# A change to a kernel

A Trainium2 kernel in raw Bass for eight cores. Each change is traced through the code before it is run; then its result is given, and at the end why.

## The inputs

From the reference program:

~~~python
D_MODEL = 1024
BATCH = 8
SEQ = 8192
DEPTH = 1
DEC_BATCH = 16
DEC_SEQ = 32
PAST_LEN = 4096
CHUNK = 64
N_META = 16
CONV_DIM = D_MODEL // 2
CONV_W = 3
N_HEADS = 8
N_KV_HEADS = 2
HEAD_DIM = 64
GROUP = N_HEADS // N_KV_HEADS
Q_DIM = N_HEADS * HEAD_DIM
KV_DIM = N_KV_HEADS * HEAD_DIM
MIX_DIM = CONV_DIM + Q_DIM
IN_DIM = 3 * CONV_DIM + Q_DIM + 2 * KV_DIM
WINDOW = 128
WIN_CHUNKS = WINDOW // CHUNK
N_BUCKETS = 32
MAX_DISTANCE = 128
D_FF = 4 * D_MODEL
EPS = 1e-6
SPLITS = [CONV_DIM, 2 * CONV_DIM, 3 * CONV_DIM, 3 * CONV_DIM + Q_DIM, 3 * CONV_DIM + Q_DIM + KV_DIM]
kernel_name = "hybrid_conv_swa_sink_stream_step"
def setup_inputs(seed: int = 0) -> dict:
    key = jax.random.key(seed)
    ks = jax.random.split(key, 20)
    n_win = min(WINDOW, PAST_LEN)
    f32 = jnp.float32
    nrm = lambda k, s, sc: jax.random.normal(k, s, f32) * sc
    gain = lambda k, s: 1.0 + 0.02 * jax.random.normal(k, s, f32)
    return {
        "x_prompt": nrm(ks[0], (BATCH, SEQ, D_MODEL), 1.0),
        "x_sample": nrm(ks[1], (DEC_BATCH, DEC_SEQ, D_MODEL), 1.0),
        "cache_k": nrm(ks[2], (DEPTH, DEC_BATCH, n_win, N_KV_HEADS, HEAD_DIM), 1.0),
        "cache_v": nrm(ks[3], (DEPTH, DEC_BATCH, n_win, N_KV_HEADS, HEAD_DIM), 1.0),
        "cache_meta_k": nrm(ks[4], (DEPTH, DEC_BATCH, N_META, N_KV_HEADS, HEAD_DIM), 1.0),
        "cache_meta_v": nrm(ks[5], (DEPTH, DEC_BATCH, N_META, N_KV_HEADS, HEAD_DIM), 1.0),
        "state_conv": nrm(ks[6], (DEPTH, DEC_BATCH, CONV_W - 1, CONV_DIM), 1.0),
        "meta_tokens": nrm(ks[7], (N_META, D_MODEL), 1.0),
        "norm_mix": gain(ks[8], (DEPTH, D_MODEL)),
        "w_in": nrm(ks[9], (DEPTH, D_MODEL, IN_DIM), D_MODEL ** -0.5),
        "conv_w": nrm(ks[10], (DEPTH, CONV_W, CONV_DIM), CONV_W ** -0.5),
        "attn_sinks": nrm(ks[11], (DEPTH, N_HEADS), 0.5),
        "rel_bias_table": nrm(ks[12], (N_BUCKETS, N_HEADS), 0.2),
        "norm_conv_out": gain(ks[13], (DEPTH, CONV_DIM)),
        "norm_attn_out": gain(ks[14], (DEPTH, Q_DIM)),
        "w_out": nrm(ks[15], (DEPTH, MIX_DIM, D_MODEL), MIX_DIM ** -0.5),
        "norm_mlp": gain(ks[16], (DEPTH, D_MODEL)),
        "w_up": nrm(ks[17], (DEPTH, D_MODEL, D_FF), D_MODEL ** -0.5),
        "w_down": nrm(ks[18], (DEPTH, D_FF, D_MODEL), D_FF ** -0.5),
        "norm_final": gain(ks[19], (D_MODEL,)),
    }
~~~

## The kernel

This version passes the check below. Parts that the changes do not touch are left out, as marked.

~~~python
import contextlib
import math
import numpy as np
import concourse.bass as bass
import concourse.mybir as mybir
from concourse.bass_utils import run_bass_kernel_spmd
F32 = mybir.dt.float32
BF16 = mybir.dt.bfloat16
AF = mybir.ActivationFunctionType
ALU = mybir.AluOpType
AX = mybir.AxisListType
D = 1024
# ... lines 13 to 16 left out
D_FF = 4096
# ... lines 18 to 22 left out
def _t5_bucket_np(rp):
    rp = np.asarray(rp, dtype=np.int32)
    nb = 16
    max_exact = 8
    ret = np.where(rp > 0, nb, 0)
    n = np.abs(rp)
    nf = np.maximum(n, 1).astype(np.float32)
    large = max_exact + (np.log(nf / np.float32(max_exact)) / np.float32(math.log(128 / max_exact))
                         * np.float32(nb - max_exact)).astype(np.int32)
    large = np.minimum(large, nb - 1)
    return ret + np.where(n < max_exact, n, large)
def _onehot_const():
    oh = np.zeros((32, GLEN + 1), np.float32)
    j = np.arange(GLEN)
    oh[_t5_bucket_np(j - 255), j] = 1.0
    return oh
def _mirror_const():
    m = np.zeros((128, 192), np.float32)
# ... lines 41 to 50 left out
class Signals:
    def __init__(self):
        self.at = {}
        self.n = {}
        self.sem = {}
    def did(self, kind, key=None, by=1):
        self.n[kind] = self.n.get(kind, 0) + by
        self.at[kind, key] = self.n[kind]
        return self.sem.get(kind), by
    def on(self, kind, key=None):
        return self.sem.get(kind), self.at.get((kind, key), 1)
class Plan:
    MM = 0.216
    def __init__(self, s_tok):
        self.NP = (s_tok - 512) // 512 + 2
        assert s_tok == 512 * (self.NP - 1) and self.NP >= 3
# ... lines 67 to 72 stand in the diff
        self.conv_done = set()
        self.lay()
        self.order = {e: [s[2] for s in sorted(v)] for e, v in self.steps.items()}
        self.xb_use = {}
        uses = [k for k in self.order["act"] if k[0] in ("A", "G", "J")]
        self.xb_use = {k: i for i, k in enumerate(uses)}
        self.xb_list = uses
    def tiles(self, p):
        return 3 if p == 0 else 2 if p == self.NP - 1 else 4
    def prompt_tiles(self, p):
        return 2 if p in (0, self.NP - 1) else 4
    def rows(self, p, s):
# ... lines 85 to 93 left out
    def kv_rows(self, p):
        if p == 0:
            return [("meta", 0, 16), ("s0", 272, 32), ("s1", 304, 32)]
        if p == self.NP - 1:
            return [("last", 128, 128)]
        return []
    def put(self, e, t, *label):
        self.steps[e].append((t, len(self.steps[e]), label))
    def later(self, t, dur, *label):
        self.timed.append((t, len(self.timed), dur, label))
        self.timed.sort()
    def pe(self, dur, label):
# ... lines 106 to 111 stand in the diff
            self.put("act", end + 0.1, *label)
            if kind == "kv":
                self.put("sp", end + 2.0, *label)
        elif kind == "c":
            self.put("act", end + 0.1, "cc", *key)
# ... lines 117 to 133 stand in the diff
            self.later(end + 1.5, 0.3, "Z", *key)
        elif kind == "Z":
            self.put("act", end + 0.1, "r2", *key)
            p, t = key
            for half in range(2):
                self.later(end + 1.5, 4 * self.MM, "OC", p, t, half)
                self.later(end + 1.5, 4 * self.MM, "OA", p, t, half)
        elif kind in ("OC", "OA"):
            self.put("dve", end + 0.1, "hc" if kind == "OC" else "ha", *key)
            if kind == "OA" and key[2] == 1:
                p, t, _ = key
                if p == 0 or p - 1 in self.up_done:
                    self.mlp_norm(end + 2.0, p, t)
                else:
                    self.held.append((p, t))
        elif kind == "up":
            self.put("act", end + 0.1, "ru", *key)
            self.put("dve", end + 0.8, "sq", *key)
            q, ph, f = key
            if ph == 1 and f == 15:
                self.up_done.add(q)
                for i, (p, t) in enumerate(self.held):
                    self.mlp_norm(end + 0.5 + 2 * i, p, t)
                self.held = []
            if f % 4 == 3:
                self.slot_free[16 * q + 8 * ph + f // 4] = end
        elif kind == "dn":
            self.put("dve", end + 0.1, "da", *key)
            q, ph, half, s = key
            if s == self.tiles(q) - 1:
                for part in range(2):
                    self.slot_free[16 * q + 8 * ph + 4 + 2 * half + part] = end
            if ph == 1 and half == 1:
                self.put("act", end + 1.5, "J", q, s)
                self.put("dve", end + 3.5, "J", q, s)
                self.put("pool", end + 5.2, "Y", q, s)
                if q + 2 < self.NP:
                    for r in ([s, 3] if (q, s) == (0, 2) else [s]):
                        if r < self.tiles(q + 2):
                            self.put("pool", end + 14.0, "X", q + 2, r)
    def mlp_norm(self, at, p, t):
        self.put("act", at, "G", p, t)
        self.put("dve", at + 1.9, "G", p, t)
        self.put("sp", at + 3.4, "G", p, t)
    def next_timed(self):
# ... lines 179 to 184 stand in the diff
            self.pe(dur, label)
    def mains(self, p):
        out = []
        if p < self.NP:
            w = 8 * self.MM * self.width(p) / 512
            out += [(w, ("K", p))] + [(w, ("q", p, j)) for j in range(4)] + [(w, ("V", p))]
            out += [(1.0, ("kv", p, i)) for i in range(len(self.kv_rows(p)))]
            for j in range(4):
                out += [(w, (what, p, j)) for what in ("c", "u", "b")]
        q = p - 1
        if q >= 0:
            w = 8 * self.MM * self.tokens(q) / 512
            for ph in range(2):
                out += [(w, ("up", q, ph, f)) for f in range(16)]
                out += [(16 * self.MM, ("dn", q, ph, half, s)) for half in range(2) for s in range(self.tiles(q))]
        return out
    def lay(self):
        for i, (s, _, _) in enumerate(self.norm_subs(0)):
            self.put("act", 5.0 + 4 * i, "A", 0, s)
            self.put("dve", 7.0 + 4 * i, "A", 0, s)
            self.put("sp", 8.5 + 4 * i, "A", 0, s)
        for p in range(self.NP + 1):
            begin = self.now
            mains = self.mains(p)
# ... lines 209 to 215 stand in the diff
                for i in range(n):
                    at = first + i * gap
                    t, j = divmod(i, 4)
                    self.later(at, 0.7, "S", p, t, j)
                    self.later(at + 17.0, 0.3, "PV", p, t, j)
                    if j == 3:
                        self.later(at + 18.0, 0.3, "M", p, t)
            if p + 1 < self.NP:
                for i, (s, _, _) in enumerate(self.norm_subs(p + 1)):
                    at = begin + (28.0 + 4 * i if p == 0 else 46.0 + 16 * i)
                    if p >= 1:
                        self.put("pool", at - 13.0, "XS", p + 1, s)
                    self.put("act", at, "A", p + 1, s)
                    self.put("dve", at + 1.9, "A", p + 1, s)
                    self.put("sp", at + 3.4, "A", p + 1, s)
            for dur, label in mains:
                while self.timed and self.timed[0][0] <= self.now:
                    self.next_timed()
                self.pe(dur, label)
            while self.timed:
                self.now = max(self.now, self.timed[0][0])
                self.next_timed()
        for n in range(16 * self.NP):
            self.put("pool", 40.0 + n if n < 4 else self.slot_free[n - 4] + 0.2, "W", n)
def build(S_TOK):
    plan = Plan(S_TOK)
    NP = plan.NP
    nc = bass.Bass("TRN2", target_bir_lowering=False)
    G = Signals()
    did, on = G.did, G.on
    def din(name, shape, dt=F32):
        return nc.dram_tensor(name, list(shape), dt, kind="ExternalInput").ap()
    def dout(name, shape, dt=F32):
        return nc.dram_tensor(name, list(shape), dt, kind="ExternalOutput").ap()
    xp_d = din("xp", [S_TOK, D])
    xs_d = din("xs", [64, D])
    ck_d = din("ck", [128, 2, 128])
    cv_d = din("cv", [128, 2, 128])
    cmk_d = din("cmk", [16, 2, 128])
    cmv_d = din("cmv", [16, 2, 128])
    sconv_d = din("sconv", [128, 4, 2, 2])
    meta_d = din("meta", [16, D])
    gmix_d = din("gmix", [1, D])
    gmlp_d = din("gmlp", [1, D])
    gfin_d = din("gfin", [1, D])
    gcv_d = din("gcv", [128, 4])
    gatt_d = din("gatt", [128, 4])
    convw_d = din("convw", [128, 4, 3])
    sinks_d = din("sinks", [1, 8])
# ... lines 265 to 274 stand in the diff
    pv_d = dout("pv", [128, 128])
    pmk_d = dout("pmk", [16, 128])
    pmv_d = dout("pmv", [16, 128])
    pconv_d = dout("pconv", [128, 4, 2])
    sk_d = dout("sk", [64, 128])
    sv_d = dout("sv", [64, 128])
    sconvo_d = dout("sconvo", [128, 4, 2, 2])
    gscr = nc.dram_tensor("gscr", [8, GLEN + 1], BF16, kind="Internal").ap()
    w_s = nc.dram_tensor("w_s", [16, 128, 8, 512], BF16, kind="Internal").ap()
    with contextlib.ExitStack() as st:
        def sb(name, shape, dt):
            return st.enter_context(nc.sbuf_tensor("s_" + name, list(shape), dt))
        def ps(name, shape, dt):
            return st.enter_context(nc.psum_tensor("p_" + name, list(shape), dt))
        bank = [ps("bank%d" % i, [128, 512], F32) for i in range(4)]
# ... lines 290 to 292 left out
        WIN = sb("WIN", [128, 6, 8, 384], BF16)
        WOUT = sb("WOUT", [128, 8, D], BF16)
# ... lines 295 to 298 left out
        xh = [[sb("xh%d%d" % (p, s), [128, D], F32) for s in range(4)] for p in range(2)]
        gmix = sb("gmix", [128, D], F32)
        gmlp = sb("gmlp", [128, D], F32)
        gfin = sb("gfin", [128, D], F32)
        xb = [sb("xb%d" % i, [128, D], BF16) for i in range(2)]
        stage = sb("stage", [128, D], F32)
# ... lines 305 to 312 left out
        tmp = [sb("tmp%d" % i, [128, 512], F32) for i in range(2)]
# ... lines 314 to 317 left out
        ycsq = [sb("ycsq%d" % i, [128, 512], BF16) for i in range(2)]
        yaT = sb("yaT", [128, 4, 128], BF16)
        sq = sb("sq", [128, 4, 128], BF16)
        PP = [sb("PP%d" % i, [128, 2, 256], BF16) for i in range(2)]
        PT = [sb("PT%d" % i, [128, 4, 128], BF16) for i in range(3)]
# ... lines 323 to 344 left out
        kvst = {"meta": tmp[0][:, 0:256], "s0": rt[1][:, 0:256], "s1": rt[1][:, 256:512], "last": stage[:, 0:256]}
# ... lines 346 to 350 left out
        def col(kind, p, s, i):
            c = (("A", "G", "J").index(kind) * 8 + (p % 2) * 4 + s) * 3 + i
# ... lines 353 to 362 left out
        def pair_no(p, t, j):
            before = sum(plan.tiles(x) for x in range(p))
# ... lines 365 to 369 left out
        def up_no(q, ph, f):
            return q * 32 + ph * 16 + f
        ups = [(q, ph, f) for q in range(NP) for ph in range(2) for f in range(16)]
        convs = [(p, j) for p in range(NP) for j in range(4)]
# ... lines 374 to 391 left out
        def xb_before(label):
            n = plan.xb_use[label]
# ... lines 394 to 396 left out
            if kind == "J":
                return None
            return ("xt%d" % s if kind == "A" else "ht%d" % s), p
        def conv_parts(p, j):
            u = uc[j % 2]
            if p:
                T = plan.width(p)
                return [(slice(0, T), u[:, 2:2 + T], [u[:, i:i + T] for i in range(3)], slice(0, T), slice(0, T))]
            sam = u[:, 274:342].rearrange("p (a w) -> p a w", a=2)
            return [(slice(0, 272), u[:, 2:274], [u[:, 16 + i:272 + i] for i in range(3)], slice(16, 272), slice(0, 256)),
                    (slice(272, 336), sam[:, :, 2:34], [sam[:, :, i:i + 32] for i in range(3)], slice(272, 336),
                     slice(256, 320))]
        def shaped(ap, like):
            return ap.rearrange("p (a w) -> p a w", a=2) if len(like.shape) == 3 else ap
        bank_of = {}
        def pe_program(e):
# ... lines 413 to 415 left out
            def take(key, emptied):
# ... lines 417 to 420 left out
                bank_of[key] = r
                free[r] = emptied
                return bank[r]
            def wcols(bl):
                return bl // 3, (bl % 3) * 128
            def block(key, p, bl, emptied):
                W = plan.width(p)
                out = take(key, emptied)
                piece, c = wcols(bl)
                if p == 0:
                    e.wait_ge(*on("win%d" % piece))
                for k in range(8):
                    ins = e.matmul(out[:, 0:W], lhsT=WIN[:, piece, k, c:c + 128], rhs=xsT[:, k, 0:W], start=(k == 0),
                                   stop=(k == 7))
                ins.then_inc(*did("ip", key))
            def tables():
# ... lines 437 to 446 left out
            def K(p):
                for s, _, _ in plan.norm_subs(p):
# ... lines 449 to 452 left out
            def V(p):
                out = take(("V", p), ("vc", p))
                for t in range(plan.prompt_tiles(p)):
                    for k in range(8):
                        ins = e.matmul(out[:, t * 128:t * 128 + 128], lhsT=xsT[:, k, q0(p, t):q0(p, t) + 128],
                                       rhs=WIN[:, 0, k, 128:256], start=(k == 0), stop=(k == 7))
                ins.then_inc(*did("ip", ("V", p)))
            def kv(p, i):
                name, c0, n = plan.kv_rows(p)[i]
                out = take(("kv", name), ("kvc", name))
                for k in range(8):
                    ins = e.matmul(out[0:n, 0:256], lhsT=xsT[:, k, c0:c0 + n], rhs=WIN[:, 0, k, 0:256], start=(k == 0),
# ... lines 465 to 468 left out
            def u(p, j):
                block(("u", p, j), p, 7 + 3 * j, ("cu", (p, j)))
            def b(p, j):
                block(("b", p, j), p, 8 + 3 * j, ("yb", (p, j)))
            def zc(p, j):
                e.wait_ge(*on("ysq", (p, j)))
                if fetched:
                    e.wait_ge(*on(*fetched[-1]))
                for t in range(plan.tiles(p)):
                    n = plan.rows(p, t)
                    ins = e.matmul(zcol(p, t, 0)[0:n, :], lhsT=ycsq[j % 2][:, t * 128:t * 128 + n], rhs=ones[:],
                                   start=(j + t == 0), stop=(j == 3), skip_group_check=True)
                ins.then_inc(*did("zc", (p, j)))
            def S(p, t, j):
# ... lines 483 to 485 left out
                if n:
                    e.wait_ge(*on("nr", pairs[n - 1]))
# ... lines 488 to 507 left out
            def PV(p, t, j):
                n = pair_no(p, t, j)
                pt = PT[n % 3]
                if j == 0:
                    e.wait_ge(*on("vc", p))
                    if n:
                        e.wait_ge(*on("ya", tiles[tile_no(p, t) - 1]))
# ... lines 515 to 518 left out
                e.wait_ge(*on("pt%d" % (n % 3), n))
                for h in range(2):
                    rows, cols = slice(64 * h, 64 * h + 64), slice(64 * h, 64 * h + 64)
                    for w in range(2):
                        if (p, t) == (0, 2):
                            for s in range(2):
                                ins = e.matmul(OO[rows, j, 32 * s:32 * s + 32], lhsT=Vsm[:, s, w, cols],
                                               rhs=pt[:, 2 * h + w, 32 * s:32 * s + 32], start=(j + w + s == 0), stop=False,
                                               skip_group_check=True)
                        else:
                            ins = e.matmul(OO[rows, j, :], lhsT=VV[:, t + w, cols], rhs=pt[:, 2 * h + w, :],
                                           start=(j + w == 0), stop=False, skip_group_check=True)
                ins.then_inc(*did("pv", (p, t, j)))
            def M(p, t):
                n = tile_no(p, t)
                e.wait_ge(*on("pm%d" % (n % 2), n))
# ... lines 535 to 547 left out
            def Z(p, t):
# ... lines 549 to 553 left out
                for j in range(4):
                    ins = e.matmul(zcol(p, t, 1)[0:n, :], lhsT=sq[:, j, 0:n], rhs=ones[:], start=False, stop=(j == 3),
                                   skip_group_check=True)
                ins.then_inc(*did("za", (p, t)))
            def OC(p, t, half):
                n = plan.rows(p, t)
                e.wait_ge(*on("yct", (p, 3)))
                if p == 0:
                    e.wait_ge(*on("wout"))
                out = take(("OC", p, t, half), ("hc", (p, t, half)))
                for k in range(4):
                    ins = e.matmul(out[0:n, :], lhsT=ycT[:, k, t * 128:t * 128 + n],
                                   rhs=WOUT[:, k, half * 512:half * 512 + 512], start=(k == 0), stop=(k == 3))
                ins.then_inc(*did("op", ("C", p, t, half)))
            def OA(p, t, half):
                n = plan.rows(p, t)
                e.wait_ge(*on("ya", (p, t)))
                out = take(("OA", p, t, half), ("ha", (p, t, half)))
                for k in range(4):
                    ins = e.matmul(out[0:n, :], lhsT=yaT[:, k, 0:n], rhs=WOUT[:, 4 + k, half * 512:half * 512 + 512],
                                   start=(k == 0), stop=(k == 3))
                ins.then_inc(*did("op", ("A", p, t, half)))
            def up(q, ph, f):
                n = 16 * q + 8 * ph + f // 4
                T = plan.tokens(q)
                if ph == 0 and f == 0:
# ... lines 580 to 582 left out
                out = take(("up", q, ph, f), ("ru", (q, ph, f)))
                for k in range(8):
                    ins = e.matmul(out[:, 0:T], lhsT=ring[n % 4][:, k, (f % 4) * 128:(f % 4) * 128 + 128],
                                   rhs=h1nT[:, k, 0:T], start=(k == 0), stop=(k == 7))
                ins.then_inc(*did("up", (q, ph, f)))
            def dn(q, ph, half, s):
                n = 16 * q + 8 * ph + 4 + 2 * half
                m = plan.rows(q, s)
                out = take(("dn", q, ph, half, s), ("da", (q, ph, half, s)))
                e.wait_ge(*on("w%d" % (n % 4), n))
                for f in range(16):
                    if half == 0 and s == 0:
                        e.wait_ge(*on("sq", (q, ph, f)))
# ... lines 596 to 599 left out
                ins.then_inc(*did("dn", (q, ph, half, s)))
# ... lines 601 to 604 left out
            go = dict(T=tables, K=K, q=q, V=V, kv=kv, c=c, u=u, b=b, zc=zc, S=S, PV=PV, M=M, Z=Z, OC=OC, OA=OA, up=up, dn=dn)
            for step in plan.order["pe"]:
                go[step[0]](*step[1:])
        def act_program(e):
            def norm(kind, p, s, n, src):
# ... lines 610 to 614 left out
                e.activation(out=junk[0:n, :], in_=src, func=AF.Square, accum_out=col(kind, p, s, 0)[0:n, :]).then_inc(
                    *did("ns", key))
                e.wait_ge(*on("ns", key))
                e.activation(out=col(kind, p, s, 1)[0:n, :], in_=col(kind, p, s, 0)[0:n, :], func=AF.Ln, scale=1.0 / D,
# ... lines 619 to 622 left out
            def A(p, s):
                n = {a: c for a, _, c in plan.norm_subs(p)}[s]
                src, event = x_src(p, s)
                e.wait_ge(*on(*event))
                norm("A", p, s, n, src[0:n, :])
            def G_(p, s):
                n = plan.rows(p, s)
                e.wait_ge(*on("ha", (p, s, 1)))
                norm("G", p, s, n, xh[p % 2][s][0:n, :])
            def J(p, s):
                n = plan.rows(p, s)
                e.wait_ge(*on("da", (p, 1, 1, s)))
                norm("J", p, s, n, xh[p % 2][s][0:n, :])
            def K(p):
                src = bank[bank_of["K", p]]
                e.wait_ge(*on("ip", ("K", p)))
                if p == 0:
                    e.wait_ge(*on("zero"))
                    e.activation(out=KM[:, 0:16], in_=src[:, 0:16], func=AF.Copy)
                    e.activation(out=KTs[:, :, 128:160], in_=src[:, 272:336].rearrange("p (s c) -> p s c", s=2), func=AF.Copy)
                    e.activation(out=KT[:, 128:384], in_=src[:, 16:272], func=AF.Copy).then_inc(*did("kt", p))
# ... lines 644 to 646 left out
                T, Tb = plan.width(p), 128 * plan.prompt_tiles(p - 1)
                e.activation(out=KT[:, 0:128], in_=KT[:, Tb:Tb + 128], func=AF.Copy).then_inc(*did("kp", p))
                e.wait_ge(*on("kp", p))
                e.activation(out=KT[:, 128:128 + T], in_=src[:, 0:T], func=AF.Copy).then_inc(*did("kt", p))
            def q(p, j):
                W = plan.width(p)
# ... lines 653 to 655 left out
                e.activation(out=qT[:, j, 0:W], in_=bank[bank_of["q", p, j]][:, 0:W], func=AF.Copy, scale=0.125).then_inc(
                    *did("qc", (p, j)))
            def V(p):
# ... lines 659 to 668 left out
                e.activation(out=VV[:, 1:1 + n, :], in_=bank[bank_of["V", p]][:, 0:n * 128].rearrange(
                    "p (t c) -> p t c", t=n), func=AF.Copy).then_inc(*did("vc", p))
            def kv(p, i):
                name, _, n = plan.kv_rows(p)[i]
                src = bank[bank_of["kv", name]]
                e.wait_ge(*on("ip", ("kv", name)))
                if name == "meta":
                    e.wait_ge(*on("gv"))
                    e.activation(out=vmb[:], in_=src[0:16, 128:256], func=AF.Copy).then_inc(*did("vn", name))
                elif name != "last":
                    e.activation(out=Vsm[0:32, i - 1, 1, :], in_=src[0:32, 128:256], func=AF.Copy).then_inc(*did("vn", name))
                e.activation(out=kvst[name][0:n, :], in_=src[0:n, 0:256], func=AF.Copy).then_inc(*did("kvc", name))
            def cc(p, j):
                m = 4 * p + j
                src = bank[bank_of["c", p, j]]
                e.wait_ge(*on("ip", ("c", p, j)))
                if m >= 2:
                    e.wait_ge(*on("yb", convs[m - 2]))
                for cols, to, _, _, _ in conv_parts(p, j):
                    ins = e.activation(out=to, in_=shaped(src[:, cols], to), func=AF.Copy)
                ins.then_inc(*did("cc", (p, j)))
            def ct(p, j):
                e.wait_ge(*on("cu", (p, j)))
                e.wait_ge(*on("small"))
                for _, _, taps, _, res in conv_parts(p, j):
                    ins = e.activation(out=shaped(tmp[j % 2][:, res], taps[0]), in_=taps[0], func=AF.Copy,
                                       scale=convw[:, j, 0:1])
                ins.then_inc(*did("ct", (p, j)))
            def cy(p, j):
# ... lines 698 to 710 stand in the diff
                e.wait_ge(*on("mx", (p, t, j)))
                for h in range(2):
                    e.activation(out=SS[0:r, h, 0:KW], in_=SS[0:r, h, 0:KW], func=AF.Exp,
                                 bias=acol(n, 0, h)[0:r, :], accum_out=acol(n, 1, h)[0:r, :]).then_inc(
                                     *did("ex", (p, t, j, h)))
            def oq(p, t):
                n = plan.rows(p, t)
                m = tile_no(p, t)
                e.wait_ge(*on("ov", (p, t)))
                if m:
                    e.wait_ge(*on("za", tiles[m - 1]))
                e.activation(out=sq[:, :, 0:n], in_=OO[:, :, 0:n], func=AF.Square).then_inc(*did("osq", (p, t)))
            def r2(p, t):
                n = plan.rows(p, t)
                e.wait_ge(*on("za", (p, t)))
                e.wait_ge(*on("zc", (p, 3)))
                if p >= 2 and t < plan.tiles(p - 2):
                    e.wait_ge(*on("ha", (p - 2, t, 1)))
# ... lines 729 to 733 left out
            def ru(q, ph, f):
                n = up_no(q, ph, f)
                T = plan.tokens(q)
                e.wait_ge(*on("up", (q, ph, f)))
                if n >= 2:
                    e.wait_ge(*on("sq", ups[n - 2]))
# ... lines 740 to 743 left out
                e.activation(out=rt[n % 2][:, 0:T], in_=bank[bank_of["up", q, ph, f]][:, 0:T], func=AF.Relu).then_inc(
                    *did("ru", (q, ph, f)))
            go = dict(A=A, G=G_, J=J, K=K, q=q, V=V, kv=kv, cc=cc, ct=ct, cy=cy, ex=ex, oq=oq, r2=r2, ru=ru)
            for step in plan.order["act"]:
                go[step[0]](*step[1:])
        def dve_program(e):
# ... lines 750 to 761 left out
            def tables():
                for c in range(4):
                    e.wait_ge(*on("bm", c))
                    src = bank[bank_of["bias", c]][:].rearrange("p (h c) -> p h c", h=2)
                    e.tensor_copy(out=bias[:, 2 * c:2 * c + 2, 0:256], in_=src).then_inc(*did("bs", c))
                for c in range(4):
                    e.wait_ge(*on("bm", 4 + c))
                    src = bank[bank_of["biass", c]][0:64, :].rearrange("p (h c) -> p h c", h=2)
                    e.tensor_copy(out=BS[0:64, 2 * c:2 * c + 2, 0:256], in_=src).then_inc(*did("bs", 4 + c))
# ... lines 771 to 788 left out
            def norm(kind, p, s, n, src, gain, out, event):
                e.wait_ge(*on("rs", (kind, p, s)))
                e.scalar_tensor_tensor(out=out, in0=src, scalar=col(kind, p, s, 2)[0:n, :], in1=gain[0:n, :], op0=ALU.mult,
                                       op1=ALU.mult).then_inc(*did(event, (p, s)))
            def A(p, s):
                n = {a: c for a, _, c in plan.norm_subs(p)}[s]
                src, _ = x_src(p, s)
                norm("A", p, s, n, src[0:n, :], gmix, xb[plan.xb_use["A", p, s] % 2][0:n, :], "xn")
            def G_(p, s):
                n = plan.rows(p, s)
                norm("G", p, s, n, xh[p % 2][s][0:n, :], gmlp, xb[plan.xb_use["G", p, s] % 2][0:n, :], "hn")
            def J(p, s):
                n = plan.rows(p, s)
                xx = xh[p % 2][s][0:n, :]
                norm("J", p, s, n, xx, gfin, xx, "y")
            def cu(p, j):
                u = uc[j % 2]
                src = bank[bank_of["u", p, j]]
                parts = conv_parts(p, j)
# ... lines 808 to 813 left out
                    sam = u[:, 274:342].rearrange("p (a w) -> p a w", a=2)
                    e.tensor_copy(out=sam[:, :, 0:2], in_=sctx[:, j, :, :])
                e.wait_ge(*on("ip", ("u", p, j)))
                for cols, to, _, _, _ in parts:
                    ins = e.tensor_tensor(out=to, in0=shaped(src[:, cols], to), in1=to, op=ALU.mult)
                ins.then_inc(*did("cu", (p, j)))
                e.wait_ge(*on("cu", (p, j)))
                T = 272 if p == 0 else plan.width(p)
                if p == 0:
                    e.tensor_copy(out=sctxo[:, j, :, :], in_=sam[:, :, 32:34]).then_inc(*did("sctxo", j))
                e.tensor_copy(out=ctx[:, j, :], in_=u[:, T:T + 2]).then_inc(*did("ctx", (p, j)))
# ... lines 825 to 831 stand in the diff
                        o = shaped(t[:, res], taps[i])
# ... lines 833 to 839 stand in the diff
                ins.then_inc(*did("yb", (p, j)))
            def mx(p, t, j):
                n = pair_no(p, t, j)
                r = plan.rows(p, t)
                table_ = B0 if (p, t) == (0, 0) else BS if (p, t) == (0, 2) else bias
                for h in range(2):
                    e.wait_ge(*on("sc", (p, t, j, h)))
                e.tensor_tensor(out=SS[0:r, :, 0:KW], in0=SS[0:r, :, 0:KW], in1=table_[0:r, j:j + 5:4, 0:KW],
                                op=ALU.add).then_inc(*did("sb", n))
                e.wait_ge(*on("sb", n))
                e.tensor_reduce(out=acol(n, 0, 0, 2)[0:r, :], in_=SS[0:r, :, 0:KW], axis=AX.X, op=ALU.max,
                                negate=True).then_inc(*did("mx", (p, t, j)))
            def nr(p, t, j):
# ... lines 853 to 858 left out
                if n >= 2:
                    e.wait_ge(*on("pt%d" % ((n - 2) % 3), n - 2))
                if j == 0 and m >= 2:
                    e.wait_ge(*on("pm%d" % (m % 2), m - 2))
# ... lines 863 to 865 left out
                e.tensor_tensor(out=PP[n % 2][0:r, :, :], in0=SS[0:r, :, 0:256], in1=inv.to_broadcast([r, 2, 256]),
                                op=ALU.mult).then_inc(*did("nr", (p, t, j)))
            def ya(p, t):
# ... lines 869 to 871 left out
                if m:
                    e.wait_ge(*on("op", ("A",) + tiles[m - 1] + (1,)))
                g = gatt[:].rearrange("p (j o) -> p j o", o=1).to_broadcast([128, 4, n])
                e.tensor_tensor(out=yaT[:, :, 0:n], in0=OO[:, :, 0:n], in1=g, op=ALU.mult).then_inc(*did("ya", (p, t)))
            def hc(p, t, half):
                n = plan.rows(p, t)
                xx = xh[p % 2][t][0:n, half * 512:half * 512 + 512]
                e.wait_ge(*on("op", ("C", p, t, half)))
                e.wait_ge(*on("r2", (p, t)))
                e.wait_ge(*on(*x_event(p, t)))
                e.scalar_tensor_tensor(out=xx, in0=bank[bank_of["OC", p, t, half]][0:n, :], scalar=rcol(p, t, 2)[0:n, :],
                                       in1=xx, op0=ALU.mult, op1=ALU.add).then_inc(*did("hc", (p, t, half)))
            def ha(p, t, half):
                n = plan.rows(p, t)
                xx = xh[p % 2][t][0:n, half * 512:half * 512 + 512]
                e.wait_ge(*on("op", ("A", p, t, half)))
                e.wait_ge(*on("hc", (p, t, half)))
                e.scalar_tensor_tensor(out=xx, in0=bank[bank_of["OA", p, t, half]][0:n, :], scalar=rcol(p, t, 3)[0:n, :],
                                       in1=xx, op0=ALU.mult, op1=ALU.add).then_inc(*did("ha", (p, t, half)))
            def sq_(q, ph, f):
                n = up_no(q, ph, f)
                T = plan.tokens(q)
                r = rt[n % 2][:, 0:T]
                e.wait_ge(*on("ru", (q, ph, f)))
                if f == 0 and n:
                    b, bh = (q, 0) if ph else (q - 1, 1)
                    e.wait_ge(*on("dn", (b, bh, 1, plan.tiles(b) - 1)))
                e.tensor_tensor(out=hidT[:, f, 0:T], in0=r, in1=r, op=ALU.mult).then_inc(*did("sq", (q, ph, f)))
            def da(q, ph, half, s):
                n = plan.rows(q, s)
                xx = xh[q % 2][s][0:n, half * 512:half * 512 + 512]
                e.wait_ge(*on("dn", (q, ph, half, s)))
                if ph:
                    e.wait_ge(*on("da", (q, 0, half, s)))
                else:
                    e.wait_ge(*on("ha", (q, s, half)))
                e.tensor_tensor(out=xx, in0=bank[bank_of["dn", q, ph, half, s]][0:n, :], in1=xx, op=ALU.add).then_inc(
                    *did("da", (q, ph, half, s)))
            zeros()
# ... lines 911 to 937 stand in the diff
                    m = n - 4
                    q, mi = m // 16, m % 16
                    if mi % 8 < 4:
                        e.wait_ge(*on("up", (q, mi // 8, (mi % 8) * 4 + 3)))
                    else:
                        e.wait_ge(*on("dn", (q, mi // 8, (mi % 8 - 4) // 2, plan.tiles(q) - 1)))
                if n < 16:
                    e.wait_ge(*on("cs%d" % n))
                e.dma_start(out=ring[n % 4][:], in_=w_s[i]).then_inc(*did("w%d" % (n % 4), n, 16))
            def XS(p, s):
                n = plan.norm_subs(p)[s][2]
# ... lines 949 to 964 left out
            go = dict(W=W, XS=XS, X=X, Y=Y)
            for step in plan.order["pool"]:
                go[step[0]](*step[1:])
# ... lines 968 to 971 left out
        def sp_program(e):
            def init():
                e.dma_start(out=table[:], in_=table_d).then_inc(*did("table", None, 16))
                e.dma_start(out=ohs, in_=oh_d).then_inc(*did("oh", None, 16))
                for s in (3, 0, 1, 2):
                    n = {a: c for a, _, c in plan.norm_subs(0)}[s]
# ... lines 978 to 983 left out
                for to, src in ((convw, convw_d), (gcv, gcv_d), (gatt, gatt_d),
                                (sctx, sconv_d), (gmlp, gmlp_d.partition_broadcast(128)),
                                (gfin, gfin_d.partition_broadcast(128))):
                    e.dma_start(out=to[:], in_=src).then_inc(*did("small", None, 16))
            def tables():
# ... lines 989 to 1007 left out
            def kv(p, i):
                name, _, n = plan.kv_rows(p)[i]
# ... lines 1010 to 1020 left out
            def A(p, s):
# ... lines 1022 to 1025 left out
                e.dma_start_transpose(out=xsT[:, :, c0:c0 + n], in_=xb[plan.xb_use["A", p, s] % 2][0:n, :]).then_inc(
                    *did("xt%d" % s, p, 16))
            def G_(p, s):
# ... lines 1029 to 1032 left out
                e.dma_start_transpose(out=h1nT[:, :, s * 128:s * 128 + n],
                                      in_=xb[plan.xb_use["G", p, s] % 2][0:n, :]).then_inc(*did("ht%d" % s, p, 16))
            def pt(p, t, j):
                n = pair_no(p, t, j)
                r = plan.rows(p, t)
                e.wait_ge(*on("nr", (p, t, j)))
                if n >= 3:
                    e.wait_ge(*on("pv", pairs[n - 3]))
                e.dma_start_transpose(out=PT[n % 3][:, :, 0:r], in_=PP[n % 2][0:r].rearrange("p h c -> p (h c)")).then_inc(
                    *did("pt%d" % (n % 3), n, 16))
            def pm(p, t):
# ... lines 1044 to 1047 left out
                e.dma_start_transpose(out=PTm[m % 2][:, :, 0:r], in_=Pm[m % 2][0:r].rearrange("p h c -> p (h c)")).then_inc(
                    *did("pm%d" % (m % 2), m, 16))
            init()
            go = dict(A=A, G=G_, kv=kv, pt=pt, pm=pm)
            first = True
            for step in plan.order["sp"]:
                if first and not (step[0] == "A" and step[1] == 0):
                    tables()
                    cache()
                    first = False
                go[step[0]](*step[1:])
# ... lines 1059 to 1070 left out
        for kind in sorted(G.n):
            G.sem[kind] = st.enter_context(nc.semaphore("s_" + kind))
            G.n[kind] = 0
        block = st.enter_context(nc.Block())
        @block.tensor
        def _(e):
            pe_program(e)
        @block.scalar
        def _(e):
            act_program(e)
        @block.vector
        def _(e):
            dve_program(e)
        @block.gpsimd
        def _(e):
            pool_program(e)
        @block.sync
        def _(e):
# ... lines 1089 to 1095 left out
def kernel(x_prompt, x_sample, cache_k, cache_v, cache_meta_k, cache_meta_v, state_conv, meta_tokens,
           norm_mix, w_in, conv_w, attn_sinks, rel_bias_table, norm_conv_out, norm_attn_out, w_out,
           norm_mlp, w_up, w_down, norm_final):
    f = lambda a: np.ascontiguousarray(np.asarray(a, dtype=np.float32))
    x_prompt = f(x_prompt)
    x_sample = f(x_sample)
    B, S_TOK, _ = x_prompt.shape
    ncores = 8
    assert B == ncores
    nc = _get_nc(S_TOK)
    heads = [h for j in range(4) for h in (j, 4 + j)]
    qcols = np.concatenate([np.arange(64) + 64 * h for h in heads])
    w_in0 = f(w_in)[0]
# ... lines 1109 to 1119 stand in the diff
        "meta": f(meta_tokens), "gmix": f(norm_mix).reshape(1, D), "gmlp": f(norm_mlp).reshape(1, D),
# ... lines 1121 to 1127 stand in the diff
    cmk = f(cache_meta_k)[0].reshape(16, 16, 128)
    cmv = f(cache_meta_v)[0].reshape(16, 16, 128)
    sc = f(state_conv)[0]
    in_maps = []
    two = lambda a, c: np.ascontiguousarray(a[2 * c:2 * c + 2].transpose(1, 0, 2))
    for c in range(ncores):
        m = dict(common)
        m["xp"] = x_prompt[c]
        m["xs"] = np.ascontiguousarray(x_sample[2 * c:2 * c + 2].reshape(64, D))
        m["ck"] = two(ck, c)
        m["cv"] = two(cv, c)
        m["cmk"] = two(cmk, c)
        m["cmv"] = two(cmv, c)
        m["sconv"] = np.ascontiguousarray(sc[2 * c:2 * c + 2].reshape(2, 2, 4, 128).transpose(3, 2, 0, 1))
# ... lines 1142 to 1144 left out
    y_prompt = np.stack([R[c]["yp"] for c in range(ncores)]).astype(np.float32)
    y_sample = np.concatenate([R[c]["ys"].reshape(2, 32, D) for c in range(ncores)]).astype(np.float32)
    p_k = np.stack([R[c]["pk"].reshape(128, 2, 64) for c in range(ncores)])[None].astype(np.float32)
    p_v = np.stack([R[c]["pv"].reshape(128, 2, 64) for c in range(ncores)])[None].astype(np.float32)
    p_mk = np.stack([R[c]["pmk"].reshape(16, 2, 64) for c in range(ncores)])[None].astype(np.float32)
    p_mv = np.stack([R[c]["pmv"].reshape(16, 2, 64) for c in range(ncores)])[None].astype(np.float32)
    p_conv = np.stack([R[c]["pconv"].transpose(2, 1, 0).reshape(2, 512) for c in range(ncores)])[None].astype(np.float32)
    s_k = np.concatenate([R[c]["sk"].reshape(2, 32, 2, 64) for c in range(ncores)])[None].astype(np.float32)
    s_v = np.concatenate([R[c]["sv"].reshape(2, 32, 2, 64) for c in range(ncores)])[None].astype(np.float32)
    s_conv = np.concatenate([R[c]["sconvo"].transpose(2, 3, 1, 0).reshape(2, 2, 512) for c in range(ncores)])[None].astype(np.float32)
    return (y_prompt, y_sample, p_k, p_v, p_mk, p_mv, p_conv, s_k, s_v, s_conv)
~~~

## The check

Each version is built for the chip and then run in the instruction-level simulator with its race detector on. The run must end, and the outputs must be finite and agree with the reference within bounds. A version can fail by a data race, a semaphore race, a deadlock, NaN or inf, wrong values, a read of memory that it has not written, or a refusal by the build. The simulator fills memory that was never written with NaN and refuses most reads of bytes that still belong to an earlier tile.

## Change 1, to the kernel above

~~~diff
--- before.py
+++ after.py
@@ -67,6 +67,7 @@
         self.steps = {e: [] for e in ("pe", "act", "dve", "pool", "sp")}
         self.now = 25.0
         self.timed = []
+        self.scores = 0.0
         self.slot_free = {}
         self.up_done = set()
         self.held = []
@@ -106,6 +107,8 @@
         self.put("pe", self.now, *label)
         self.now += dur
         end, kind, key = self.now, label[0], label[1:]
+        if kind == "S":
+            self.scores = end
         if kind == "T":
             self.put("dve", end, "T")
         elif kind in ("K", "q", "V", "kv"):
@@ -117,17 +120,18 @@
         elif kind == "u":
             self.put("dve", end + 0.1, "cu", *key)
             self.put("act", end + 1.2, "ct", *key)
+            self.put("dve", end + 2.1, "c2", *key)
         elif kind == "b":
-            self.put("dve", end + 0.4, "c2", *key)
+            self.put("dve", end + 1.3, "c3", *key)
             self.put("act", end + 3.2, "cy", *key)
             self.later(end + 5.5, 0.3, "zc", *key)
         elif kind == "S":
             self.put("dve", end + 0.1, "mx", *key)
             self.put("act", end + 0.9, "ex", *key)
-            self.put("dve", end + 2.1, "nr", *key)
-            self.put("sp", end + 3.4, "pt", *key)
+            self.put("dve", end + 3.2, "nr", *key)
+            self.put("sp", end + 4.4, "pt", *key)
             if key[2] == 3:
-                self.put("sp", end + 3.5, "pm", *key[:2])
+                self.put("sp", end + 4.5, "pm", *key[:2])
         elif kind == "M":
             self.put("act", end + 0.1, "oq", *key)
             self.put("dve", end + 0.1, "ya", *key)
@@ -179,6 +183,8 @@
         at, _, dur, label = self.timed.pop(0)
         if label[0] == "Z" and label[1] not in self.conv_done:
             self.later(at + 2.0, dur, *label)
+        elif label[0] == "S" and self.now < self.scores + 4.3:
+            self.later(max(at, self.scores + 4.3), dur, *label)
         else:
             if label[0] == "zc" and label[2] == 3:
                 self.conv_done.add(label[1])
@@ -209,7 +215,7 @@
             length = sum(m[0] for m in mains)
             if p < self.NP:
                 n = 4 * self.tiles(p)
-                first = begin + (sum(m[0] for m in mains[:6]) + 1.0 if p else length + 2.0)
+                first = begin + sum(m[0] for m in mains[:6]) + 1.0
                 gap = max(5.0, (begin + length + 10.0 - 32.0 - first) / n) if p else 5.5
                 if p == 0:
                     self.later(first - 0.1, 2.0, "T")
@@ -265,10 +271,10 @@
     table_d = din("table", [32, 8])
     oh_d = din("oh", [32, GLEN + 1])
     mir_d = din("mir", [128, 192])
-    win_d = din("win", [6, 128, 8, 384])
-    wout_d = din("wout", [128, 8, D])
-    wup_d = din("wup", [8, 128, 8, 512])
-    wdn_d = din("wdn", [8, 128, 8, 512])
+    win_d = din("win", [D, 2304])
+    wout_d = din("wout", [D, D])
+    wup_d = din("wup", [D, D_FF])
+    wdn_d = din("wdn", [D_FF, D])
     yp_d = dout("yp", [S_TOK, D])
     ys_d = dout("ys", [64, D])
     pk_d = dout("pk", [128, 128])
@@ -698,13 +704,13 @@
                 m = 4 * p + j
                 T = plan.tokens(p)
                 e.wait_ge(*on("yb", (p, j)))
+                if m >= 2:
+                    e.wait_ge(*on("zc", convs[m - 2]))
+                e.activation(out=ycsq[j % 2][:, 0:T], in_=tmp[j % 2][:, 0:T], func=AF.Square).then_inc(*did("ysq", (p, j)))
                 if p:
                     e.wait_ge(*on("op", ("C", p - 1, plan.tiles(p - 1) - 1, 1)))
                 e.activation(out=ycT[:, j, 0:T], in_=tmp[j % 2][:, 0:T], func=AF.Copy, scale=gcv[:, j:j + 1]).then_inc(
                     *did("yct", (p, j)))
-                if m >= 2:
-                    e.wait_ge(*on("zc", convs[m - 2]))
-                e.activation(out=ycsq[j % 2][:, 0:T], in_=tmp[j % 2][:, 0:T], func=AF.Square).then_inc(*did("ysq", (p, j)))
             def ex(p, t, j):
                 n = pair_no(p, t, j)
                 r = plan.rows(p, t)
@@ -825,7 +831,6 @@
             def c2(p, j):
                 parts = conv_parts(p, j)
                 t = tmp[j % 2]
-                src = bank[bank_of["b", p, j]]
                 e.wait_ge(*on("ct", (p, j)))
                 for i in (1, 2):
                     for _, _, taps, _, res in parts:
@@ -833,7 +838,13 @@
                         ins = e.scalar_tensor_tensor(out=o, in0=taps[i], scalar=convw[:, j, i:i + 1], in1=o, op0=ALU.mult,
                                                      op1=ALU.add)
                     ins.then_inc(*did("tap", (p, j, i)))
-                    e.wait_ge(*on("tap", (p, j, i)))
+                    if i == 1:
+                        e.wait_ge(*on("tap", (p, j, i)))
+            def c3(p, j):
+                parts = conv_parts(p, j)
+                t = tmp[j % 2]
+                src = bank[bank_of["b", p, j]]
+                e.wait_ge(*on("tap", (p, j, 2)))
                 e.wait_ge(*on("ip", ("b", p, j)))
                 for _, _, _, cols, res in parts:
                     ins = e.tensor_tensor(out=t[:, res], in0=src[:, cols], in1=t[:, res], op=ALU.mult)
@@ -911,27 +922,36 @@
             e.wait_ge(*on("gv"))
             e.tensor_copy(out=gvb, in_=bank[bank_of["gv"]][0:8, 0:GLEN + 1]).then_inc(*did("gvb"))
             e.wait_ge(*on("gmix"))
-            go = dict(A=A, G=G_, J=J, T=tables, cu=cu, c2=c2, mx=mx, nr=nr, ya=ya, hc=hc, ha=ha, sq=sq_, da=da)
+            go = dict(A=A, G=G_, J=J, T=tables, cu=cu, c2=c2, c3=c3, mx=mx, nr=nr, ya=ya, hc=hc, ha=ha, sq=sq_, da=da)
             for step in plan.order["dve"]:
                 go[step[0]](*step[1:])
         def pool_program(e):
             def init():
                 e.wait_ge(*on("oh"))
-                e.dma_start(out=WIN[:, 0], in_=win_d[0]).then_inc(*did("win0", None, 16))
+                def win(i):
+                    return win_d[:, 384 * i:384 * i + 384].rearrange("(k p) c -> p k c", p=128)
+                e.dma_start(out=WIN[:, 0], in_=win(0)).then_inc(*did("win0", None, 16))
                 e.dma_start(out=mir, in_=mir_d).then_inc(*did("mir", None, 16))
-                e.dma_start(out=WIN[:, 1], in_=win_d[1]).then_inc(*did("win1", None, 16))
+                e.dma_start(out=WIN[:, 1], in_=win(1)).then_inc(*did("win1", None, 16))
                 e.wait_ge(*on("zero"))
                 e.dma_start(out=kst, in_=ck_d).then_inc(*did("ck", None, 16))
                 e.dma_start(out=cmk, in_=cmk_d).then_inc(*did("cmk", None, 16))
                 e.dma_start(out=cmv[:], in_=cmv_d).then_inc(*did("cmv", None, 16))
                 e.dma_start(out=Vsm[:, :, 0, :], in_=cv_d).then_inc(*did("cv", None, 16))
                 for i in range(2, 6):
-                    e.dma_start(out=WIN[:, i], in_=win_d[i]).then_inc(*did("win%d" % i, None, 16))
-                e.dma_start(out=WOUT[:], in_=wout_d).then_inc(*did("wout", None, 16))
+                    e.dma_start(out=WIN[:, i], in_=win(i)).then_inc(*did("win%d" % i, None, 16))
+                for c in range(2):
+                    e.dma_start(out=WOUT[:, :, 512 * c:512 * c + 512], in_=wout_d[:, 512 * c:512 * c + 512].rearrange(
+                        "(k p) c -> p k c", p=128)).then_inc(*did("wout", None, 16))
                 for i in range(16):
                     ph, r = i // 8, i % 8
-                    src = wup_d[ph * 4 + r] if r < 4 else wdn_d[ph * 4 + r - 4]
-                    e.dma_start(out=w_s[i], in_=src).then_inc(*did("cs%d" % i, None, 16))
+                    if r < 4:
+                        src = wup_d[:, (ph * 4 + r) * 512:(ph * 4 + r) * 512 + 512]
+                    else:
+                        half, part = (r - 4) // 2, r % 2
+                        f0 = ph * 2048 + part * 1024
+                        src = wdn_d[f0:f0 + 1024, half * 512:half * 512 + 512]
+                    e.dma_start(out=w_s[i], in_=src.rearrange("(k p) c -> p k c", p=128)).then_inc(*did("cs%d" % i, None, 16))
             def W(n):
                 i = n % 16
                 if n >= 4:
@@ -1109,11 +1129,9 @@
     cols = [np.arange(2048, 2304), 1536 + qcols]
     for j in range(4):
         cols += [512 + 128 * j + np.arange(128), 1024 + 128 * j + np.arange(128), 128 * j + np.arange(128)]
-    win = w_in0[:, np.concatenate(cols)].reshape(8, 128, 6, 384).transpose(2, 1, 0, 3)
+    win = w_in0[:, np.concatenate(cols)]
     w_out0 = f(w_out)[0]
-    wout = w_out0[np.concatenate([np.arange(512), 512 + qcols])].reshape(8, 128, D).transpose(1, 0, 2)
-    wup = f(w_up)[0].reshape(8, 128, 8, 512).transpose(2, 1, 0, 3)
-    wdn = f(w_down)[0].reshape(2, 2, 8, 128, 2, 512).transpose(0, 4, 1, 3, 2, 5).reshape(8, 128, 8, 512)
+    wout = w_out0[np.concatenate([np.arange(512), 512 + qcols])]
     pk = lambda v: np.ascontiguousarray(v.reshape(-1, 128).T)
     convw = np.ascontiguousarray(f(conv_w)[0].reshape(3, 4, 128).transpose(2, 1, 0))
     common = {
@@ -1121,7 +1139,7 @@
         "gcv": pk(f(norm_conv_out)[0]), "gatt": pk(f(norm_attn_out)[0][qcols]),
         "gfin": f(norm_final).reshape(1, D), "convw": convw, "sinks": f(attn_sinks).reshape(1, 8),
         "table": f(rel_bias_table), "oh": _onehot_const(), "mir": _mirror_const(), "win": np.ascontiguousarray(win),
-        "wout": np.ascontiguousarray(wout), "wup": np.ascontiguousarray(wup), "wdn": np.ascontiguousarray(wdn),
+        "wout": np.ascontiguousarray(wout), "wup": f(w_up)[0], "wdn": f(w_down)[0],
     }
     ck = f(cache_k)[0].reshape(16, 128, 128)
     cv = f(cache_v)[0].reshape(16, 128, 128)
~~~

### Trace

1. Hunks in order.
 - `self.scores` added; `pe` stores the end of the last "S".
 - DVE `c2` moves to u end+2.1 and a new `c3` goes at b end+1.3 (`tmp`, `uc`, the b bank, "tap", "yb").
 - `nr`, `pt` and `pm` move to S end+3.2, +4.4 and +4.5.
 - `next_timed` re-queues an S that would start less than 4.3 after the previous S ended.
 - For p=0, `first` no longer waits for all mains.
 - `win`, `wout`, `wup` and `wdn` become plain 2-D DRAM inputs, rearranged inside the DMAs; "wout" is raised by two DMAs.
 - `cy` writes `ycsq` before `ycT`.
 - The host arrays match the new layouts.

2. Weight layouts. Old win was `.reshape(8,128,6,384).transpose(2,1,0,3)`, so piece i holds [p,k,c] from row 128k+p, column 384i+c. The new `win(i)` gives the same. Old wdn index ph*4+half*2+part covers rows ph*2048+part*1024. In the new code, r=4..7 gives half=(r-4)//2 and part=r%2, so r=5 is half 0, part 1: the same block. wup column (ph*4+r)*512 matches too. All these DMAs are issued from Pool, where the Trainium skill places casting DMAs (SWDGE). Innermost runs stay contiguous (384 or 512 elements). Values close.

3. "wout": could PE pass on one half? `did("wout", None, 16)` runs twice, so `at` ends at 32. PE is emitted before Pool in the real pass, with values from the counting pass, as "small" already relies on with several DMAs. The wait is for 32, the full total, so both halves have landed.

4. `c2`/`c3`: is c3 ever ordered ahead of c2? The gap between them is w+1.3-2.1. The smallest w is 8*0.216*256/512=0.864 (last p), so c3 comes 0.064 later; for p=0 (W=336) w=1.134. c3 waits `on("tap",(p,j,2))`, which replaces the dropped wait, then ip b. `cc` still waits yb before reusing `uc`. Closed.

5. `cy`: `ycsq` waits zc of m-2 and `ycT` waits op C of p-1. Both read `tmp` after yb, and the next `ct` on that `tmp` waits its `cu`, which waits a `cc` that sits behind this `cy` on the ACT queue. Closed.

6. The S throttle. Question: can S entries change order? A re-queued S takes time `max(at, self.scores + 4.3)`, while the following S keeps its nominal time. If S(n) is pushed beyond the nominal time of S(n+1), the list yields S(n+1) first. p=1 is the tight case: projections 18*1.728=31.104; q=0 has 320 tokens, so up is 1.08*32=34.56 and dn is 12*3.456=41.472; length 107.136. first=6*1.728+1=11.368; (107.136+10-32-11.368)/16=4.61, so gap=5.0. `timed` is drained at the end of p=0, so p=1 begins clean.

7. Times for p=1 relative to `begin`. Nominal S0..S6: 11.368, 16.368, 21.368, 26.368, 31.368, 36.368, 41.368. PVn is Sn+17.
 - V ends 10.368, c0 12.096. S0 runs to 12.796. u0 14.524, b0 16.252 (zc0 at 21.752), c1 17.980.
 - S1 runs to 18.680. u1 20.408, b1 22.136 (zc1 at 27.636).
 - S2 is popped at 22.136, below 22.980, and re-queued. zc0 to 22.436, c2 24.164, S2 to 24.864.
 - u2 26.592: S3 re-queued to 29.164. b2 28.320 (zc2 at 33.820), zc1 28.620, PV0 28.920, c3 (PE label "c", j=3) 30.648, S3 to 31.348.
 - u3 33.076: S4 (31.368) re-queued to 35.648. b3 34.804 (zc3 at 40.304), PV1 35.104, zc2 35.404.
 - up0 36.484: S4 starts and ends at 37.184. Its lag is 5.116, more than one gap.
 - S5 (36.368) is popped at once: 37.184 < 41.484, so it is re-queued to 41.484.
 - up1 38.264, up2 39.344, PV2 39.644, up3 40.724, zc3 41.024, up4 42.104.

8. At 42.104 the head of `timed` is S6 at 41.368, ahead of S5 at 41.484. The test `self.now < self.scores + 4.3` is 42.104 < 41.484: false. S6 is therefore put on PE before S5; S5 is then popped at 41.484, found too soon after S6's end at 42.804, and pushed to 47.104.

9. Does anything tolerate that order? `S` has `if n: e.wait_ge(*on("nr", pairs[n - 1]))`, with n from `pair_no`, which counts by p, t, j and not by plan order. The full definition of `pairs` is left out, but `pairs[n - 1]` is the preceding (p,t,j). So S(1,1,2) on PE waits for nr(1,1,1). That nr is a DVE step created by `pe` for S(1,1,1), queued at that S's end+3.2, and its data come from mx and ex, where `mx` waits `on("sc", (p,t,j,h))` from the same S. That S stands behind the blocked one on PE, whose matmuls run in program order per the Trainium skill. DVE also holds mx and nr of (1,1,2) ahead of those of (1,1,1), and they wait for the blocked S. The cycle has no exit.

10. Could float rounding undo it? The margin is 0.116 between 41.368 and 41.484 and 0.62 on the second test; rounding is far smaller. The plan is fixed Python arithmetic, so the order is the same on every run.

11. Remaining place: the earlier p=0 tables and scores. The first T is popped once kv meta ends, ahead of S0. With gap 5.5 and 1.134-long mains, S lag is small, and SP `tables()` and `cache()` precede its first kv step. Some waits there are left out. No fault shows.

12. Weighing: layouts, "wout" and the tap split hold. The throttle reverses two S steps in p=1 against their own nr chain, on every schedule. The forecast is that PE, DVE and then all queues stop in the second pass.

Verdict before the run: it deadlocks (chance of passing: 6 in 100).

### Result

The version deadlocked.

~~~text
DeadlockException: Deadlock detected!
simulate(): machine quiescent with 5 timeline(s) still parked — deadlock:
  Core 0: DVE waits for PE, PE waits for DVE.
  Core 0: DVE is stuck at I-26196 (EventSemaphore, just before kernel.py:858): s_sc (Sem178) is 34 and must be >= 35. PE I-928 (Matmult, kernel.py:512) would add 1, but comes 2 instructions after I-926, where PE is stuck; 485 more instructions would add to it.
  Core 0: PE is stuck at I-926 (EventSemaphore, just before kernel.py:511): s_nr (Sem159) is 17 and must be >= 22. DVE I-26213 (TensorTensor, kernel.py:877) would add 1, but comes 17 instructions after I-26196, where DVE is stuck; 242 more instructions would add to it.
  Core 0: SP is stuck at I-34252 (EventSemaphore, just before kernel.py:1061): s_nr (Sem159) is 17 and must be >= 18. DVE I-26213 (TensorTensor, kernel.py:877) would add 1, but comes 17 instructions after I-26196, where DVE is stuck; 242 more instructions would add to it.
  Core 0: PL is stuck at I-33192 (EventSemaphore, just before kernel.py:966): s_up (Sem187) is 5 and must be >= 8. PE I-940 (Matmult, kernel.py:591) would add 1, but comes 14 instructions after I-926, where PE is stuck; 538 more instructions would add to it.
  Core 0: ACT is stuck at I-20585 (EventSemaphore, just before kernel.py:719): s_mx (Sem157) is 17 and must be >= 18. DVE I-26200 (TensorReduce, kernel.py:861) would add 1, but comes 4 instructions after I-26196, where DVE is stuck; 242 more instructions would add to it.
~~~

## Trying a fix

Step 9 found it. PE needs `s_nr` 22, the count of nr(1,1,1), pushed behind four later pairs; DVE's `s_sc` 35 belongs to (1,1,2). This repair moves later S steps along with a deferred one, and ties PV and M to S, because accumulated delay could exceed their fixed 17.0 and 18.0.

~~~diff
--- before.py
+++ after.py
@@ -131,6 +131,8 @@
             self.put("dve", end + 3.2, "nr", *key)
             self.put("sp", end + 4.4, "pt", *key)
+            self.later(end + 16.3, 0.3, "PV", *key)
             if key[2] == 3:
                 self.put("sp", end + 4.5, "pm", *key[:2])
+                self.later(end + 17.3, 0.3, "M", *key[:2])
         elif kind == "M":
             self.put("act", end + 0.1, "oq", *key)
@@ -185,5 +187,7 @@
             self.later(at + 2.0, dur, *label)
         elif label[0] == "S" and self.now < self.scores + 4.3:
-            self.later(max(at, self.scores + 4.3), dur, *label)
+            shift = self.scores + 4.3 - at
+            self.timed = [(x[0] + shift,) + x[1:] if x[3][0] == "S" else x for x in self.timed]
+            self.later(at + shift, dur, *label)
         else:
             if label[0] == "zc" and label[2] == 3:
@@ -224,7 +228,4 @@
                     t, j = divmod(i, 4)
                     self.later(at, 0.7, "S", p, t, j)
-                    self.later(at + 17.0, 0.3, "PV", p, t, j)
-                    if j == 3:
-                        self.later(at + 18.0, 0.3, "M", p, t)
             if p + 1 < self.NP:
                 for i, (s, _, _) in enumerate(self.norm_subs(p + 1)):
~~~

A deferred S moves all queued S steps by the same amount, so their order and their gap of at least 5.0 remain. PV and M enter the queue only after their S, at the old distances from its end, so neither can overtake it. The new risk is that later PV, Z and OA steps interleave differently with the norms and the shared banks, or that a left-out wait hides a second fault. The drain still empties every pass, so passing is likely. Chance of passing: 82 in 100.

The patched version passed the check.

The pass confirms that the pass-1 deadlock is gone and that outputs agree, though the patched version was not run on a chip. The patch cures the fault and keeps the throttle. It gives up catching up: one deferral moves all queued scores. Tying PV and M to S was not tested alone. The Z branch, `self.later(at + 2.0, dur, *label)`, also moves one item alone; by the printed times Z starts after `conv_done`.

## Why change 1 failed

PE runs its steps in plan order, and each S waits for the nr of the preceding pair, so the planner has to emit S steps in pair order. The rule comes from the code's waits and the in-order queues. Before the change no S was re-queued, and nominal times at least 5.0 apart kept the order. The Trainium skill's hang page lists unsatisfiable waits as a cause, so a chip would hang too (not run).

The trace in hindsight. The forecast was right. Step 8 decided it, and steps 7, 9 and 10 hold with it. Step 9 relied on the left-out definition of `pairs`; the wait for the unreached nr bears it out. Step 8 stops at the first push to 47.104; the awaited count shows that S(1,1,1) slid further, to tenth among the nr steps of pass 1. Step 11 left pass 0 open because some waits are unprinted; the counts show that its 12 pairs finished. Steps 2 to 5, on weights, "wout", taps and `cy`, were out of the first run's reach in their values; the patched version keeps those hunks and its outputs agree with the reference.

To carry over. When a planner delays one item of a chain whose waits follow a fixed index, simulate the queue until the delay exceeds the spacing and check that no later item of the chain overtakes the delayed one, and that no step that needs its result but is scheduled from nominal times does so either.
